# A change to a kernel

A Trainium2 kernel in Tile. Each change is traced through the code before it is run; then its result is given, and at the end why.

## The inputs

From the reference program:

~~~python
D_MODEL = 4096
BATCH = 1
SEQ = 128
DEPTH = 1
DEC_BATCH = 1
DEC_SEQ = 256
PAST_LEN = 128
GRID_W = 64
MIX_WIDTH = D_MODEL
RET_DK = 256
RET_DV = 256
RET_HEADS = D_MODEL // 512
RET_WIDTH = RET_HEADS * RET_DV
GDN_DK = 128
GDN_DV = 128
GDN_HEADS = D_MODEL // 256
GDN_WIDTH = GDN_HEADS * GDN_DV
CONV_K = 5
CHUNK = 64
ROPE_BASE = 10000.0
EPS = 1e-6
PROJ_SIZES = (RET_HEADS * RET_DK, RET_HEADS * RET_DK, RET_WIDTH, RET_WIDTH,
              GDN_HEADS * GDN_DK * 2 + GDN_WIDTH, GDN_WIDTH,
              GDN_HEADS, GDN_HEADS, GDN_HEADS, GDN_HEADS)
PROJ_DIM = sum(PROJ_SIZES)
kernel_name = "hybrid_retention_gdn_diffusion_step"
_first_inputs = setup_inputs
_narrow_inputs = setup_inputs
~~~

The reference program's inputs, by name, type and shape:

~~~text
x_prompt: float32 [1, 128, 4096]
x_sample: float32 [1, 256, 4096]
state_ret_fwd: float32 [1, 1, 8, 256, 256]
state_ret_bwd: float32 [1, 1, 8, 256, 256]
state_gdn_fwd: float32 [1, 1, 16, 128, 128]
state_gdn_bwd: float32 [1, 1, 16, 128, 128]
c: float32 [1, 4096]
c_ctx: float32 [4096]
w_ada: float32 [1, 4096, 12288]
b_ada: float32 [1, 12288]
norm_w: float32 [1, 4096]
w_in: float32 [1, 4096, 16448]
ret_decay_fwd: float32 [1, 8]
ret_decay_bwd: float32 [1, 8]
conv_w: float32 [1, 5, 6144]
gdn_a_log_fwd: float32 [1, 16]
gdn_a_log_bwd: float32 [1, 16]
gdn_dt_bias_fwd: float32 [1, 16]
gdn_dt_bias_bwd: float32 [1, 16]
gdn_norm_w: float32 [1, 128]
w_out: float32 [1, 4096, 4096]
final_norm_w: float32 [4096]
~~~

## The kernel

This version passes the check below. Parts that the changes do not touch are left out, as marked.

~~~python
from contextlib import ExitStack
import concourse.bass as bass
import concourse.tile as tile
from concourse import mybir
from concourse._compat import with_exitstack
F32 = mybir.dt.float32
F32R = mybir.dt.float32r
AF = mybir.ActivationFunctionType
ALU = mybir.AluOpType
AX = mybir.AxisListType
PSUM = bass.MemoryType.PSUM
DRAM = bass.MemoryType.DRAM
D = 4096
NK = 32
T = 384
EPS = 1e-6
NEG = -1e30
C_ID, C_TF, C_TB, C_NF, C_NB, C_ONE, C_SEL = 0, 128, 256, 384, 512, 640, 768
C_N = 770
R_ROPE, R_D, R_T = 0, 512, 896
R_N = 902
SEGS = ((0, 128), (128, 384))
SIZES = (2, 2, 2, 2, 4, 4, 4, 4, 4, 4)
LENT = (9, 13, 17, 21)
FIRST = (0, 1, 2, 3) + LENT
STAGES = (tuple((g, 0, 2) for g in FIRST),
# ... lines 27 to 34 left out
TAIL = 8
ADA_RING = 5
RAW_LIVE = 8
SLOT = 1000.0
PRE = 5
RING = 5
RAW_RING = 4
PACE = 1.4
CG = 166e3
CR = 45e3
COST = {"gates": 35e3, "gdn": CG, "ret": CR}
FMIN = 0.5
FLOOR = 600.0
GATE = 1500
FMAX = 1.0
MARGIN = 1200.0
MIN_SLOT = 500.0
AHEAD = 5
LAST = 10
XLEAD = 4
LEAD = 3
WAIT1 = 5000
WAIT2 = 8000
@with_exitstack
def hybrid_step(ctx: ExitStack, tc: tile.TileContext, x_prompt, x_sample, state_ret_fwd, state_ret_bwd,
                state_gdn_fwd, state_gdn_bwd, c, c_ctx, w_ada, b_ada, norm_w, w_in, ret_decay_fwd,
                ret_decay_bwd, conv_w, gdn_a_log_fwd, gdn_a_log_bwd, gdn_dt_bias_fwd, gdn_dt_bias_bwd,
                gdn_norm_w, w_out, final_norm_w, consts, rconsts, y_prompt, y_sample, new_ret_fwd,
                new_ret_bwd, new_gdn_fwd, new_gdn_bwd):
    nc = tc.nc
    V, A, G, PE, SP = nc.vector, nc.scalar, nc.gpsimd, nc.tensor, nc.sync
    ctx.enter_context(tc.manual_schedule())
    x_unit = [x_prompt[0], x_sample[0, 0:128], x_sample[0, 128:256]]
    y_unit = [y_prompt[0], y_sample[0, 0:128], y_sample[0, 128:256]]
    w_ada, w_in, w_out = w_ada[0], w_in[0], w_out[0]
    s_ret = (state_ret_fwd[0, 0], state_ret_bwd[0, 0])
    s_gdn = (state_gdn_fwd[0, 0], state_gdn_bwd[0, 0])
    n_ret = (new_ret_fwd[0, 0], new_ret_bwd[0, 0])
    n_gdn = (new_gdn_fwd[0, 0], new_gdn_bwd[0, 0])
    const = ctx.enter_context(tc.tile_pool(name="const", bufs=1))
    upool = ctx.enter_context(tc.tile_pool(name="upool", bufs=1))
    wpool = ctx.enter_context(tc.tile_pool(name="wpool", bufs=2))
    dpool = ctx.enter_context(tc.tile_pool(name="dpool", bufs=1, space=DRAM))
    ps_main = ctx.enter_context(tc.tile_pool(name="ps_main", bufs=1, space=PSUM))
    uh, ul = [None] * (NK // 2), [None] * (NK // 2)
    def pair(part, m, dtype=F32R):
        return upool.tile([128, 2, T], dtype, tag=f"{part}{m}", name=f"{part}{m}")
    def high(k):
        return uh[k // 2][:, k % 2]
    def low(k):
        return ul[k // 2][:, k % 2]
    ident = const.tile([128, 128], F32, name="ident")
    half_c = const.tile([128, 2, 12], F32, name="half_c")
    mid_ctx = ExitStack()
    mid = mid_ctx.enter_context(tc.tile_pool(name="mid", bufs=1))
    rawp = mid_ctx.enter_context(tc.tile_pool(name="rawp", bufs=1))
    neg = mid.tile([128, 2, 128], F32, name="neg")
    cw = mid.tile([128, 240], F32, name="cw")
    gnw = mid.tile([128, 1], F32, name="gnw")
    cst = mid.tile([128, 2 * NK + 32], F32, name="cst")
    sel = mid.tile([128, 2], F32, name="sel")
    rcon = mid.tile([128, R_N], F32, name="rcon")
    gt_beta = mid.tile([128, 2, 16, 3], F32, name="gt_beta")
    gt_ngc = mid.tile([128, 2, 16, 3], F32, name="gt_ngc")
    gt_eg = mid.tile([128, 2, 16, 3], F32, name="gt_eg")
    gt_neg = mid.tile([128, 2, 16, 3], F32, name="gt_neg")
    gt_egt = mid.tile([128, 2, 16, 3], F32, name="gt_egt")
    gt_ket = mid.tile([128, 2, 16, 3], F32, name="gt_ket")
    lgam = mid.tile([128, 2, 8], F32, name="lgam")
    rq_dec = mid.tile([128, 2, 2, 8], F32, name="rq_dec")
    rk_dec = mid.tile([128, 2, 8], F32, name="rk_dec")
    G.memset(half_c[:, 0], -0.5)
    G.memset(half_c[:, 1], 0.5)
    def power(out, x, plus):
        n = 1
        for v in x.shape[1:]:
            n *= v
        e = half_c[:, plus, 0:n]
        if len(x.shape) == 3:
            e = e.rearrange("p (a b) -> p a b", a=x.shape[1])
        elif len(x.shape) == 4:
            e = e.rearrange("p (a b c) -> p a b c", a=x.shape[1], b=x.shape[2])
        G.tensor_tensor(out, x, e, op=ALU.pow)
    d_part = dpool.tile([32, 128, 4 * T], F32, name="d_part")
    d_gc = dpool.tile([96, 128], F32, name="d_gc")
    d_m = [dpool.tile([48, 1024], F32, name=f"d_m{i}") for i in range(2)]
    d_x = [dpool.tile([48, 1024], F32, name=f"d_x{i}") for i in range(2)]
    d_mix = [dpool.tile([128, T], F32, name=f"d_mix{i}") for i in range(NK)]
    d_gate = dpool.tile([2, D], F32, name="d_gate")
    bg_list = []
    urgent = []
    clock = {"next": 0.0, "now": 0.0}
    left, due = {}, {}
    def pace(tag, ns):
        base = -ns if ns and ns < 0 else (SLOT if ns is None else max(MIN_SLOT, PACE * ns))
        if tag[0] not in COST:
            return base
        left[tag] = left.get(tag, COST[tag[0]]) - base
        if ns and ns < 0:
            return base
        kind, p = tag
        rem, end = max(left[tag], base), tag
        if kind != "gdn" and p < 7:
            rem, end = rem + COST["gdn"], ("gdn", p + 1)
        return max(FLOOR, base * min(FMAX, max(FMIN, (due[end] - clock["now"] - MARGIN) / rem)))
    def bg_step():
        while urgent:
            try:
                return pace(("urgent", 0), next(urgent[0]))
            except StopIteration:
                urgent.pop(0)
        while bg_list:
            tag, job = bg_list[0]
            try:
                return pace(tag, next(job))
            except StopIteration:
                bg_list.pop(0)
        return SLOT
    def bg_drain(tag=None):
        while bg_list and (tag is None or any(t == tag for t, _ in bg_list)):
            bg_step()
    def slot(ns):
        clock["now"] += ns
        clock["next"] -= ns
        if clock["next"] <= 0:
            clock["next"] = max(clock["next"], -SLOT) + bg_step()
    def load_piece(src, chunks, k0, nk, ring=None):
        shape = [128, nk, len(chunks), chunks[0][1]]
        if ring:
            raw = ring(shape)
        else:
            raw = wpool.tile(shape, F32, tag="raw", name="raw", bufs=RAW_RING)
        for i, (c0, cn) in enumerate(chunks):
            SP.dma_start(out=raw[:, :, i, :],
                         in_=src[k0 * 128:(k0 + nk) * 128, c0:c0 + cn].rearrange("(k p) n -> p k n", p=128))
        return raw
    def split_tile(raw, shape, place=None):
        if place:
            h, lo = place
        else:
            h = wpool.tile(shape, F32R, tag="wh", name="wh", bufs=RING)
            lo = wpool.tile(shape, F32R, tag="wl", name="wl", bufs=RING)
        A.copy(h, raw)
        V.tensor_tensor(lo, raw, h.bitcast(F32), op=ALU.subtract)
        return h, lo
    class Gemm:
        slots = 1920.0
        def __init__(self, kind, src, chunks, ks, done, pre=None, rows=None):
            self.kind, self.src, self.chunks, self.done, self.pre = kind, src, chunks, done, pre
            self.ks = ks
            self.rows = rows or (lambda k: k)
            self.ps = self.ps_alloc = self.raw = None
            self.batch, self.lend = 2, None
            self.hold = []
            self.pieces = [(self, i) for i in range(len(ks))]
        def prepare(self, i):
            if i % 2 == 0:
                self.raw = load_piece(self.src, self.chunks, self.rows(self.ks[i]), min(2, len(self.ks) - i))
            return split_tile(self.raw[:, i % 2], [128, 2, 256], self.lend and self.lend(i))
        def compute(self, i, hl):
            if self.ps is None:
                if self.ps_alloc:
                    self.ps = [self.ps_alloc(n) for n in range(3)]
                else:
                    if self.kind == "T":
                        while urgent:
                            bg_step()
                    shape, m = ([128, T], 4) if self.kind == "T" else ([128, 512], 3)
                    self.ps = [ps_main.tile(shape, F32, tag=f"mm{n}", name=f"mm{n}") for n in range(m)]
            if self.pre and i + PRE >= len(self.ks):
                self.pre()
                self.pre = None
            self.hold.append((i, hl))
            end = len(self.ks) - 1
            if i < end and (i == 0 or i > end - self.batch):
                return 1 if self.lend and self.lend(i) else 0
            for n, ps in enumerate(self.ps):
                for m, (h, lo) in self.hold:
                    k = self.ks[m]
                    st, sp = m == 0, m == end
                    if self.kind == "T":
                        wh = h[:, n // 2, (n % 2) * 128:(n % 2) * 128 + 128]
                        wl = lo[:, n // 2, (n % 2) * 128:(n % 2) * 128 + 128]
                        PE.matmul(ps, wh, high(k), start=st, stop=False)
                        PE.matmul(ps, wh, low(k), start=False, stop=False)
                        PE.matmul(ps, wl, high(k), start=False, stop=sp)
                        slot(3 * 160)
                    else:
                        a, b = high(k)[:, n * 128:n * 128 + 128], low(k)[:, n * 128:n * 128 + 128]
                        PE.matmul(ps, a, h, start=st, stop=False)
                        PE.matmul(ps, a, lo, start=False, stop=False)
                        PE.matmul(ps, b, h, start=False, stop=sp)
                        slot(3 * 213)
                if i == end:
                    self.done(n, ps)
            n = len([m for m, _ in self.hold if m == i or not (self.lend and self.lend(m))])
            self.hold = []
            return n
    class Gates:
        slots = 0.0
        def __init__(self, done):
            self.done = done
            self.ps = None
            self.pieces = [(self, i) for i in range(0, NK, 8)]
        def prepare(self, i):
            raw = load_piece(w_in, [(16384, 64)], i, 8)
            return split_tile(raw[:, :, 0], [128, 8, 64])
        def compute(self, i, hl):
            h, lo = hl
            if self.ps is None:
                self.ps = ps_main.tile([64, T], F32, tag="mm3", name="gps")
            for j in range(8):
                k = i + j
                PE.matmul(self.ps, h[:, j], high(k), start=(k == 0), stop=False)
                PE.matmul(self.ps, h[:, j], low(k), start=False, stop=False)
                PE.matmul(self.ps, lo[:, j], high(k), start=False, stop=(k == NK - 1))
            if i + 8 == NK:
                self.done(self.ps)
            return 1
    class Ada:
        slots = 450.0
        def __init__(self, c0, width, ps_alloc, done, ring=None):
            self.c0, self.width, self.ps_alloc, self.done, self.ring = c0, width, ps_alloc, done, ring
            self.ps = None
            self.pieces = [(self, i) for i in range(0, width // 256 * NK, 4)]
        def prepare(self, i):
            return load_piece(w_ada, [(self.c0 + 256 * (i // NK), 256)], i % NK, 4, self.ring)
        def compute(self, i, raw):
            if self.ps is None:
                self.ps = self.ps_alloc()
            cs = slice(256 * (i // NK), 256 * (i // NK) + 256)
            for q in range(4):
                k = i % NK + q
                PE.matmul(self.ps[32 * q:32 * q + 32, cs], cst[:, 2 * k:2 * k + 32], raw[:, q, 0],
                          start=(k < 4), stop=(k >= NK - 4), tile_position=(0, 32 * q))
            slot(450)
            if i + 4 == self.width // 256 * NK:
                self.done(self.ps)
            return 1
    class Do:
        slots = 0.0
        def __init__(self, fn, wall=False):
            self.fn, self.wall = fn, wall
            self.pieces = [(self, 0)]
        def prepare(self, i):
            return None
        def compute(self, i, hl):
            self.fn()
            return 1
    dues = {}
    def run_pieces(pieces):
        t = 0.0
        for obj, i in pieces:
            if (id(obj), i) in dues:
                due[dues[id(obj), i]] = t
            t += obj.slots
        ready, nxt = {}, 0
        out = {"do": 0, "ada": 0, "w": 0}
        room = {"do": len(pieces), "ada": ADA_RING - 1, "w": RING - 1}
        kind = lambda o: "do" if isinstance(o, Do) else ("ada" if isinstance(o, Ada) and o.ring else "w")
        for idx, (obj, i) in enumerate(pieces):
            while nxt < len(pieces) and (nxt <= idx or not getattr(pieces[nxt - 1][0], "wall", False) and out[kind(pieces[nxt][0])] < room[kind(pieces[nxt][0])]):
                o, j = pieces[nxt]
                ready[nxt] = o.prepare(j)
                out[kind(o)] += 1
                nxt += 1
            out[kind(obj)] -= obj.compute(i, ready.pop(idx))
    st_ctx = ExitStack()
    st = st_ctx.enter_context(tc.tile_pool(name="st", bufs=1))
    ps_st = st_ctx.enter_context(tc.tile_pool(name="ps_st", bufs=2, space=PSUM))
    con = st.tile([128, C_N], F32, tag="spill", name="con", bufs=2)
    boot = st.tile([64, 4, 128], F32, tag="spill", name="boot", bufs=2)
    crow = boot[:, 0]
    SP.dma_start(out=con, in_=consts)
    SP.dma_start(out=crow[0:32], in_=c_ctx.rearrange("(k p) -> k p", p=128))
    SP.dma_start(out=crow[32:64], in_=c[0].rearrange("(k p) -> k p", p=128))
    V.tensor_copy(ident, con[:, C_ID:C_ID + 128])
    V.tensor_copy(neg.rearrange("p d s -> p (d s)"), con[:, C_NF:C_NF + 256])
    V.tensor_copy(sel, con[:, C_SEL:C_SEL + 2])
    def psb():
        return ps_st.tile([128, 512], F32, tag="s", name="s")
    ps = psb()
    PE.transpose(ps[:, 0:64], crow, ident[0:64, 0:64])
    G.memset(cst[:, 2 * NK:], 0.0)
    A.activation(cst[:, 0:2 * NK].rearrange("p (k b) -> p b k", b=2), ps[:, 0:64].rearrange("p (b k) -> p b k", b=2), AF.Silu)
    brow, nrow, grow = boot[:, 1], boot[0:32, 2], boot[0:1, 3]
    vrow = st.tile([120, 2, 128], F32, tag="u32", name="vrow", bufs=2)
    G.dma_start(out=brow, in_=b_ada[0, 0:2 * D].rearrange("(k p) -> k p", p=128))
    G.dma_start(out=nrow, in_=norm_w[0].rearrange("(k p) -> k p", p=128))
    G.dma_start(out=grow, in_=gdn_norm_w[0:1, :])
    for i in range(2):
        n0 = 120 * i
        G.dma_start(out=vrow[:, i], in_=conv_w[0].rearrange("t (n p) -> (t n) p", p=128)[n0:n0 + 120])
    bT = st.tile([128, 64], F32, name="bT")
    nT = st.tile([128, 32], F32, name="nT")
    ps = psb()
# ... lines 331 to 339 left out
    ring = lambda shape: st.tile(shape, F32, tag="adar", name="adar", bufs=ADA_RING)
    sx = st.tile([128, 3, NK // 2], F32, name="sx")
    ss = st.tile([128, 3], F32, name="ssx")
    rx = st.tile([128, 3], F32, name="rx")
    xs = [pair("uh", m, F32).rearrange("p k (n c) -> p k n c", n=3) for m in range(NK // 2)]
    def xload(m):
        for n in range(3):
            xv = xs[m][:, :, n]
            SP.dma_start(out=xv, in_=x_unit[n][:, 256 * m:256 * m + 256].rearrange("p (k c) -> p k c", c=128))
            junk = st.tile([128, 2, 128], F32, tag="u32" if n < 2 else "asb", name="junk", bufs=2)
            if n < 2:
                A.activation(junk, xv, AF.Square, accum_out=sx[:, n, m:m + 1])
            else:
                V.tensor_tensor(junk, xv, xv, op=ALU.mult)
                V.tensor_reduce(sx[:, n, m:m + 1], junk, axis=AX.XY, op=ALU.add)
    def xnorm():
        V.tensor_reduce(ss, sx, axis=AX.X, op=ALU.add)
        V.tensor_scalar(ss, ss, scalar1=1.0 / D, scalar2=EPS, op0=ALU.mult, op1=ALU.add)
        power(rx, ss, 0)
        xscale(0)
        G.dma_start(out=rcon, in_=rconsts)
    shT = st.tile([128, NK, 2], F32, name="shT")
    mT = st.tile([128, NK, 2], F32, name="mT")
    bounds = [sum(SIZES[:i]) for i in range(len(SIZES) + 1)]
    def ada_done(s, which):
        k0, nk = bounds[s], SIZES[s]
        def done(ps):
            sb = st.tile([128, 512], F32, tag="asb", name="asb", bufs=2)
            A.copy(sb[:, 0:128 * nk], ps[:, 0:128 * nk])
            bg_list.append((("u", s), fin(sb)))
            if which:
                bg_list.append((("u", s), uprep(s)))
        def fin(sb):
            yield 1000
            p2 = psb()
            for q in range(nk):
                PE.transpose(p2[:, 128 * q:128 * q + 128], sb[:, 128 * q:128 * q + 128], ident)
            yield
            p2v = p2[:, 0:128 * nk].rearrange("p (q g b) -> p q b g", g=4, b=32)[:, :, 0:2]
            bb = bT[:, 32 * which + k0:32 * which + k0 + nk].unsqueeze(2).to_broadcast([128, nk, 2])
            out = (mT if which else shT)[:, k0:k0 + nk]
            V.tensor_reduce(out, p2v, axis=AX.X, op=ALU.add)
            V.tensor_tensor(out, out, bb, op=ALU.add)
            if which:
                V.scalar_tensor_tensor(out=out, in0=out, scalar=1.0,
                                       in1=nT[:, k0:k0 + nk].unsqueeze(2).to_broadcast([128, nk, 2]),
                                       op0=ALU.add, op1=ALU.mult)
        return done
    def xscale(s):
        for m in range(bounds[s] // 2, bounds[s + 1] // 2):
            for n in range(3):
                V.tensor_scalar(xs[m][:, :, n], xs[m][:, :, n], scalar1=rx[:, n:n + 1], scalar2=None, op0=ALU.mult)
    def uprep(s):
        for m in range(bounds[s] // 2, bounds[s + 1] // 2):
# ... lines 394 to 401 left out
            for j, ps in enumerate(pk):
                k = 2 * m + j
                u32 = st.tile([128, T], F32, tag="u32", name="u32", bufs=2)
# ... lines 405 to 412 left out
    groups = []
# ... lines 414 to 421 left out
    live = []
    def new_raw(owner):
        while len(live) >= RAW_LIVE:
            bg_drain(live[0])
            assert live[0] != owner
            o = live[0]
            while live and live[0] == o:
                live.pop(0)
        live.append(owner)
        return rawp.tile([128, 768], F32, tag="raw", name="rawt", bufs=RAW_LIVE)
    def part_done(g, first, k1):
        if g >= 4 and g not in LENT:
            return (spill_done(g, groups[g][0]),)
        pre, done = sum_done(g, None if first else "sbuf", False)
        if g in LENT:
            def pre():
                if first:
                    kept[g] = [pair("ul", NK // 2 - 2 * LENT.index(g) - 1 - i, F32).rearrange("p k t -> p (k t)")
                               for i in range(2)]
            if k1 == max(b for st in STAGES for h, _, b in st if h == g):
                add = done
                def done(n, ps):
                    add(n, ps)
                    if n == (3 if groups[g][0] == "T" else 2):
                        for i in range(2):
                            G.dma_start(out=d_part[g][:, 768 * i:768 * i + 768], in_=kept[g][i])
        return done, pre
    def sum_done(g, partial, last):
        kind, own, rt = groups[g][0], owner(g), rts[g // 2]
        def pre():
            if partial != "sbuf":
                kept[g] = [new_raw(own) for _ in range(2)]
            if partial == "dram":
                for i in range(2):
                    G.dma_start(out=kept[g][i], in_=d_part[g][:, 768 * i:768 * i + 768])
        def done(n, ps):
            box = kept[g]
            if kind == "T":
                t = box[n // 2][:, T * (n % 2):T * (n % 2) + T]
                if partial:
                    V.tensor_tensor(t, ps, t, op=ALU.add)
                else:
                    A.copy(t, ps)
            else:
                for i in range(2):
                    t = box[i][:, 256 * n:256 * n + 256]
                    if partial:
                        V.tensor_tensor(t, ps[:, 256 * i:256 * i + 256], t, op=ALU.add)
                    else:
                        (A.copy if i else V.tensor_copy)(t, ps[:, 256 * i:256 * i + 256])
            if last and n == (3 if kind == "T" else 2):
                for i, nm in enumerate("vz" if g % 2 else ("qk" if own[0] == "ret" else "kq")):
                    rt[nm] = box[i]
                if g % 2 == 0:
                    bg_list.append((own, gdn(own[1], rt) if own[0] == "gdn" else ret(own[1], rt)))
        return pre, done
    def spill_done(g, kind):
        box = {}
        def done(n, ps):
            if n == 0:
                box["t"] = st.tile([128, 4 * T], F32, tag="spill", name="spill", bufs=2)
            t = box["t"]
            if kind == "T":
                (A.copy if n % 2 else V.tensor_copy)(t[:, T * n:T * n + T], ps)
            else:
                for i in range(2):
                    o = 768 * i + 256 * n
                    (A.copy if i else V.tensor_copy)(t[:, o:o + 256], ps[:, 256 * i:256 * i + 256])
            if n == (3 if kind == "T" else 2):
                G.dma_start(out=d_part[g], in_=t)
        return done
    def interleave(a, b):
        out = []
        ia = ib = 0
        while ia < len(a) or ib < len(b):
            if ib >= len(b) or (ia < len(a) and ia * len(b) <= ib * len(a)):
                out.append(a[ia])
                ia += 1
            else:
                out.append(b[ib])
                ib += 1
        return out
    def ada_units(ada):
        return [ada[i:i + 2] for i in range(0, len(ada), 2)]
    def flat(units):
        return [p for u in units for p in (u if isinstance(u, list) else [u])]
    def ada_pieces(s):
        ps = [Ada(128 * bounds[s] + D * w, 128 * SIZES[s], lambda: ps_st.tile([128, 512], F32, tag="ada", name="ada"),
                  ada_done(s, w), ring) for w in range(2)]
        return ps[0].pieces + ps[1].pieces
# ... lines 512 to 515 left out
    pieces = xl[:XLEAD] + interleave(ada_pieces(0), xl[XLEAD:])
    ahead = ada_pieces(1)
    reached = {}
    for s, segs in enumerate(STAGES):
        gp = []
        for g, k0, k1 in segs:
# ... lines 522 to 530 left out
    def bank():
        return ps_bg.tile([128, 512], F32, tag="bg", name="bg")
    def conv(dst, x, ct):
        w = lambda t: cw[:, 48 * t + ct:48 * t + ct + 1]
        A.activation(dst, x, AF.Copy, scale=w(2))
        for t in (0, 1, 3, 4):
            o = t - 2
            for a, b in SEGS:
                lo, hi = max(a, a - o), min(b, b - o)
                V.scalar_tensor_tensor(out=dst[:, lo:hi], in0=x[:, lo + o:hi + o], scalar=w(t),
                                       in1=dst[:, lo:hi], op0=ALU.mult, op1=ALU.add)
            yield 650
    def softplus(x, y, s, ac):
        V.tensor_scalar(y, x, scalar1=-1.0, scalar2=None, op0=ALU.mult)
        V.tensor_tensor(y, y, x, op=ALU.min)
        A.activation(y, y, AF.Exp)
        yield 500
        V.tensor_scalar(s, y, scalar1=2.0, scalar2=None, op0=ALU.add)
        V.reciprocal(s, s)
        yield 1200
        V.tensor_tensor(s, s, y, op=ALU.mult)
        V.tensor_tensor(y, s, s, op=ALU.mult)
        V.tensor_scalar(ac, y, scalar1=2.0 / 17.0, scalar2=2.0 / 15.0, op0=ALU.mult, op1=ALU.add)
# ... lines 554 to 558 left out
        V.tensor_tensor(ac, ac, s, op=ALU.mult)
        V.tensor_scalar(x, x, scalar1=0.0, scalar2=None, op0=ALU.max)
        V.tensor_tensor(x, x, ac, op=ALU.add)
        yield 900
    def gates(graw):
        sh = [128, 2, 16, 3]
        gall = mx.tile([128, 4, 96], F32, tag="S", name="gall", bufs=2)
        ga, t1, t2, t3 = (gall[:, i].rearrange("p (d h n) -> p d h n", d=2, h=16) for i in range(4))
        con = mx.tile([128, 3, 128], F32, tag="acc", name="con2", bufs=2)
        par = mx.tile([128, 5, 16], F32, tag="d15", name="par", bufs=2)
        G.dma_start(out=con[:, 0:2], in_=consts[:, C_TF:C_TF + 256].rearrange("p (a b) -> p a b", a=2))
        G.dma_start(out=con[:, 2], in_=consts[:, C_ONE:C_ONE + 128])
# ... lines 571 to 577 left out
        ps = bank()
# ... lines 579 to 585 left out
        V.tensor_scalar(alog, alog, scalar1=-1.0, scalar2=None, op0=ALU.mult)
        yield
        yield from softplus(ga, t1, t2, t3)
        V.tensor_tensor(ga, ga, alog.unsqueeze(3).to_broadcast(sh), op=ALU.mult)
        yield
        yield
        ps = bank()
# ... lines 593 to 600 left out
        V.tensor_scalar(fl(gt_ngc), gc, scalar1=-1.0, scalar2=None, op0=ALU.mult)
# ... lines 602 to 605 left out
        V.tensor_scalar(fl(gt_neg), fl(gt_eg), scalar1=-1.0, scalar2=None, op0=ALU.mult)
        yield 1500
        ps = bank()
        PE.transpose(ps[0:96, 0:128], gc, ident)
        yield
        gT = mx.tile([96, 128], F32, tag="d15", name="gT", bufs=2)
        V.tensor_copy(gT, ps[0:96, 0:128])
        G.dma_start(out=d_gc, in_=gT)
        yield
        V.tensor_scalar(lgam, rdec, scalar1=-1.0, scalar2=None, op0=ALU.mult)
        r1, r2, r3 = (gall[:, i, 0:16].rearrange("p (d h) -> p d h", d=2) for i in (1, 2, 3))
        yield from softplus(lgam, r1, r2, r3)
        V.tensor_scalar(lgam, lgam, scalar1=-1.0, scalar2=None, op0=ALU.mult)
# ... lines 619 to 627 left out
        V.tensor_scalar(rq_dec, rq_dec, scalar1=1.0 / 16.0, scalar2=None, op0=ALU.mult)
    def u3(ap):
        return ap.rearrange("p (n t) -> p n t", n=3)
    def gdn(p, rt):
# ... lines 632 to 636 left out
        S = []
        for i, h in enumerate(heads):
            t = mx.tile([128, 2, T], F32, tag="gr", name="gr", bufs=2)
            G.dma_start(out=t, in_=d_gc.rearrange("(d h n) t -> h d (n t)", d=2, h=16)[h].partition_broadcast(128))
            gr.append(t)
            t = mx.tile([128, 2, 2, 128], F32, tag="S", name="S", bufs=2)
# ... lines 643 to 645 left out
        for x, base in ((kT, 16), (qT, 0)):
            acc = [mx.tile([128, T], F32, tag="acc", name="acc", bufs=2) for _ in range(2)]
# ... lines 648 to 653 left out
        ss = mx.tile([128, 2, 2, 3], F32, tag="ss", name="ss")
        rs = mx.tile([128, 2, 2, 3], F32, tag="rs", name="rs")
        nk = mx.tile([128, 2, 3], F32, tag="nk", name="nk")
        r2 = mx.tile([128, 2, 3], F32, tag="r2", name="r2")
        nb = mx.tile([128, 2, 2, 3], F32, tag="nb", name="nb")
        br = mx.tile([128, 2, 2, 3], F32, tag="br", name="br")
        kts = mx.tile([128, 2, 2, 3], F32, tag="kts", name="kts")
        cq = mx.tile([128, 2, 3], F32, tag="cq", name="cq")
# ... lines 662 to 676 left out
        V.tensor_scalar(ss, ss, scalar1=EPS, scalar2=None, op0=ALU.add)
# ... lines 678 to 689 left out
        for i in range(2):
            t = mx.tile([128, 4, 128], F32, tag="kt", name="kt", bufs=2)
# ... lines 692 to 699 left out
        U = mx.tile([128, 2, 6, 128], F32, tag="U", name="U")
# ... lines 701 to 721 left out
        dd = mx.tile([128, 12, 32], F32, tag="d15", name="dd", bufs=2)
# ... lines 723 to 732 left out
        M = mx.tile([128, 32, 32], F32, tag="M", name="M")
        G.dma_start(out=M[0:48].rearrange("p i j -> p (i j)"), in_=dm)
        yield
        tmp = mx.tile([128, 1024], F32, tag="tmp", name="tmp")
# ... lines 737 to 744 left out
        G.dma_start(out=dx, in_=M[0:48].rearrange("p i j -> p (i j)"))
# ... lines 746 to 771 left out
        P1 = mx.tile([128, 6, 32], F32, tag="d15", name="P1", bufs=2)
# ... lines 773 to 804 left out
        P2 = mx.tile([128, 6, 64], F32, tag="d15", name="P2", bufs=2)
# ... lines 806 to 822 left out
        acc = [mx.tile([128, T], F32, tag="acc", name="acc", bufs=2) for _ in range(2)]
# ... lines 824 to 841 left out
        wk = [mx.tile([128, 8, 128], F32, tag=tg, name="wk") for tg in ("M", "tmp")]
# ... lines 843 to 905 left out
        for i, h in enumerate(heads):
            o = mx.tile([128, 3, 128], F32, tag="d15", name="o", bufs=2)
# ... lines 908 to 917 left out
        c2 = mx.tile([128, 2, 3], F32, tag="c2", name="c2")
        V.tensor_tensor(c2, cq, cq, op=ALU.mult)
        V.tensor_tensor(c2, c2, ss[:, 0], op=ALU.mult)
        V.tensor_scalar(c2, c2, scalar1=1.0 / 128.0, scalar2=EPS, op0=ALU.mult, op1=ALU.add)
        power(c2, c2, 0)
        V.tensor_tensor(c2, c2, cq, op=ALU.mult)
# ... lines 924 to 936 left out
    def ret(h, rt):
        q, k = (rt[x].rearrange("p (n c) -> p n c", n=3) for x in "qk")
        S = mx.tile([128, 2, 2, 256], F32, tag="M", name="Sr")
        for d in range(2):
            G.dma_start(out=S[:, :, d], in_=s_ret[d][h].rearrange("(a p) v -> p a v", p=128))
        W = mx.tile([128, 1536], F32, tag="U", name="Wr")
        PT, Dm = W[:, 0:640], W[:, 640:1024]
        dif, Db = rcon[:, R_D:R_D + 384], W[:, 1024:1408]
        V.tensor_scalar(Dm, dif, scalar1=0.0, scalar2=lgam[:, 0, h:h + 1], op0=ALU.max, op1=ALU.mult)
        V.tensor_scalar(Db, dif, scalar1=0.0, scalar2=lgam[:, 1, h:h + 1], op0=ALU.min, op1=ALU.mult)
        yield 600
        V.tensor_tensor(Dm, Dm, Db, op=ALU.subtract)
# ... lines 949 to 952 left out
        for x in (q, k):
# ... lines 954 to 956 left out
            t = mx.tile([128, 4, 2, 2, 64], F32, tag="tmp", name="rt")
# ... lines 958 to 968 left out
        for nm, x in (("q", q), ("k", k)):
            t = mx.tile([128, 2, T], F32, tag="gr", name="qkT", bufs=2)
            for a in range(2):
# ... lines 972 to 974 left out
                yield
                (A.copy if a else V.tensor_copy)(t[:, a], ps[:, 0:T])
            tt[nm] = t
        kd = mx.tile([128, 2, 256], F32, tag="kt", name="kd", bufs=2)
# ... lines 979 to 990 left out
        for o, ps, dc in ((0, b1[:, 0:128], 128), (128, b1[:, 128:384], 128), (384, b2[:, 0:256], 0)):
# ... lines 992 to 995 left out
        for n in (1, 2):
            ps = bank()
            for a in range(2):
                PE.matmul(ps, qT[:, a, 128 * n:128 * n + 128], S[:, a].rearrange("p d v -> p (d v)"), start=(a == 0), stop=(a == 1))
            pq.append(ps)
            yield
        while "v" not in rt:
            yield
        v, gz = (rt[x].rearrange("p (n c) -> p n c", n=3) for x in "vz")
        A.activation(rt["z"], rt["z"], AF.Silu)
        b1, b2 = bank(), bank()
        PE.matmul(b1[:, 0:256], PT[:, 0:128], v[:, 0], start=True, stop=True)
        PE.matmul(b1[:, 256:512], PT[:, 128:256], v[:, 1], start=True, stop=False)
        PE.matmul(b1[:, 256:512], PT[:, 384:512], v[:, 2], start=False, stop=True)
        PE.matmul(b2[:, 0:256], PT[:, 256:384], v[:, 1], start=True, stop=False)
        PE.matmul(b2[:, 0:256], PT[:, 512:640], v[:, 2], start=False, stop=True)
        yield
        o = [mx.tile([128, 2, 256], F32, tag="S", name="o_r", bufs=2) for _ in range(2)]
        ov = [o[0][:, 0], o[0][:, 1], o[1][:, 0]]
        A.copy(o[0], b1.rearrange("p (n c) -> p n c", n=2))
        A.copy(o[1][:, 0], b2[:, 0:256])
        for n in (1, 2):
            for d in range(2):
# ... lines 1019 to 1021 left out
        ss = mx.tile([128, 3], F32, tag="ss", name="ssr")
        for n in range(3):
            A.activation(Db[:, 0:256], ov[n], AF.Square, accum_out=ss[:, n:n + 1])
        V.tensor_scalar(ss, ss, scalar1=1.0 / 256.0, scalar2=EPS, op0=ALU.mult, op1=ALU.add)
        power(ss, ss, 0)
        yield
        so = mx.tile([128, 2, 2, 256], F32, tag="tmp", name="so_r")
        for d in range(2):
            ps = bank()
            for a in range(2):
                PE.matmul(ps[:, 256 * a:256 * a + 256], kd[:, d, 128 * a:128 * a + 128], v[:, 0], start=True, stop=True)
            yield
            A.copy(so[:, d], ps.rearrange("p (a c) -> p a c", a=2))
            G.dma_start(out=n_ret[d][h].rearrange("(a p) v -> p a v", p=128), in_=so[:, d])
        for n in range(3):
# ... lines 1037 to 1039 left out
        for a in range(2):
            ps = bank()
            for n in range(3):
                PE.transpose(ps[:, 128 * n:128 * n + 128], ov[n][:, 128 * a:128 * a + 128], ident)
            yield
            t = rt["q"][:, T * a:T * a + T]
            (A.copy if a else V.tensor_copy)(t, ps[:, 0:T])
            G.dma_start(out=d_mix[2 * h + a], in_=t)
        yield
    def gate_done(i):
        def done(ps):
            sb = [mx.tile([128, T], F32, tag="gsb", name="gsb", bufs=2)[:, 0:256] for _ in range(2)]
            for j in range(2):
                A.copy(sb[j], ps[:, 256 * j:256 * j + 256])
            urgent.append(fin(ps, sb))
        def fin(ps, sb):
            yield GATE
            for j in range(2):
                PE.matmul(ps[0:2, 256 * j:256 * j + 256], sel, sb[j], start=True, stop=True)
            yield
            c0 = 512 * i
            for j in range(2):
                G.dma_start(out=sb[j][0:2], in_=b_ada[0, 2 * D + c0 + 256 * j:2 * D + c0 + 256 * j + 256].partition_broadcast(2))
            yield 2000
            for j in range(2):
                V.tensor_tensor(sb[j][0:2], ps[0:2, 256 * j:256 * j + 256], sb[j][0:2], op=ALU.add)
                G.dma_start(out=d_gate[:, c0 + 256 * j:c0 + 256 * j + 256], in_=sb[j][0:2])
        return done
    def gates_done(ps):
        graw = mx.tile([64, T], F32, tag="acc", name="graw", bufs=2)
        V.tensor_copy(graw, ps)
        bg_list.append((("gates", -1), gates(graw)))
    mx = ps_bg = x64 = None
    mx_ctx = ExitStack()
    def open_mixers():
        nonlocal mx, ps_bg, x64
        bg_drain()
        st_ctx.close()
        mx = mx_ctx.enter_context(tc.tile_pool(name="mx", bufs=1))
        ps_bg = mx_ctx.enter_context(tc.tile_pool(name="ps_bg", bufs=4, space=PSUM))
        x64 = [mx.tile([128, 6, 64], F32, name=f"x64_{d}") for d in range(2)]
        G.memset(x64[0][0:32, :, 32:64], 0.0)
        G.memset(x64[1][96:128, :, 0:32], 0.0)
    pieces += Do(open_mixers).pieces + Gates(gates_done).pieces
    ada_q = []
    for i in range(8):
        ada_q += Ada(2 * D + 512 * i, 512, lambda: ps_main.tile([128, 512], F32, tag="mm3", name="adg"), gate_done(i)).pieces
    for g, (kind, chunks) in enumerate(groups):
        k0 = reached.get(g, 0)
        pre, done = sum_done(g, ("dram" if g >= 4 else "sbuf") if k0 else None, True)
        gm = Gemm(kind, w_in, chunks, list(range(k0, NK)), done, pre)
        if g % 4 == 0 and g:
            dues[id(gm), max(0, len(gm.pieces) - PRE)] = ("gdn", g // 4 - 1)
        if kind == "T":
            pieces += gm.pieces
        else:
            n, rest = len(gm.pieces), 0
            if g % 2:
                rest = min(8, n // 2)
                cnt = len(ada_q) - 16 * (7 - g // 4)
            else:
                cnt = min(16, max(0, 16 * n // (n + NK - reached.get(g + 1, 0) - 8)))
            pieces += gm.pieces[:LEAD] + interleave(gm.pieces[LEAD:n - rest], ada_q[:cnt]) + gm.pieces[n - rest:]
            ada_q = ada_q[cnt:]
    assert not ada_q
    rowk = [(2 * (j // 4) if j % 4 >= 2 else 16 + 2 * (j // 4)) + j % 2 for j in range(NK)]
    mixl = {}
    def mix_load(j):
        bg_drain(("ret" if j // 2 % 2 else "gdn", j // 4))
        while urgent:
            bg_step()
        mixl[j] = mx.tile([128, T], F32, tag="gsb", name="mixl", bufs=2)
        G.dma_start(out=mixl[j], in_=d_mix[rowk[j]])
    def mix_put(j):
        A.copy(high(j), mixl[j])
        V.tensor_tensor(low(j), mixl[j], high(j).bitcast(F32), op=ALU.subtract)
    oc = {}
    def open_out():
        bg_drain()
        mx_ctx.close()
        mid_ctx.close()
        oc["sb"] = ctx.enter_context(tc.tile_pool(name="op", bufs=1))
        oc["ps"] = ctx.enter_context(tc.tile_pool(name="ps_out", bufs=1, space=PSUM))
        oc["hw"] = oc["sb"].tile([128, 3, D], F32, name="hw")
        oc["sq"] = oc["sb"].tile([128, 3, 8], F32, name="sq")
        oc["rstd"] = oc["sb"].tile([128, 3], F32, name="rstd")
    def final(n):
        hw, r = oc["hw"], oc["rstd"][:, n:n + 1]
        V.tensor_reduce(r, oc["sq"][:, n], axis=AX.X, op=ALU.add)
        V.tensor_scalar(r, r, scalar1=1.0 / D, scalar2=EPS, op0=ALU.mult, op1=ALU.add)
        power(r, r, 0)
# ... lines 1131 to 1140 left out
    def out_done(c0):
        box = {}
        cs = slice(c0, c0 + 512)
        def pre():
            if not oc:
                open_out()
            bg_drain(("out", c0 - 512))
            op = oc["sb"]
            box["x"] = op.tile([128, 3, 512], F32, tag="xo", name="xo", bufs=1)
            box["g"] = op.tile([128, 2, 512], F32, tag="go", name="go")
            box["w"] = op.tile([128, 512], F32, tag="wo", name="wo")
            G.dma_start(out=box["g"], in_=d_gate[:, cs].partition_broadcast(128))
            G.dma_start(out=box["w"], in_=final_norm_w[cs].partition_broadcast(128))
            for m in range(3):
                G.dma_start(out=box["x"][:, m], in_=x_unit[m][:, cs])
        def done(n, ps):
            bg_list.append((("out", c0), rest(n, ps)))
        def rest(n, ps):
            yield
            t = oc["sb"].tile([128, 512], F32, tag="to", name="to", bufs=3)
            V.tensor_tensor(t, ps, box["g"][:, min(n, 1)], op=ALU.mult)
            yield
            V.tensor_tensor(t, t, box["x"][:, n], op=ALU.add)
            yield
            V.tensor_tensor(oc["hw"][:, n, cs], t, box["w"], op=ALU.mult)
            A.activation(t, t, AF.Square, accum_out=oc["sq"][:, n, c0 // 512:c0 // 512 + 1])
            yield
            if c0 + 512 == D:
                yield from final(n)
        return pre, done
    def place(i):
        m = i - NK + LAST
        return m >= 0 and [t[m].rearrange("p k t -> p (k t)")[:, 0:512].rearrange("p (a b) -> p a b", a=2)
                           for t in (uh, ul)]
    for i in range(8):
        pre, done = out_done(512 * i)
        gm = Gemm("N", w_out, [(512 * i, 256), (512 * i + 256, 256)], list(range(NK)), done, pre,
                  rows=lambda k: rowk[k])
        if i % 2:
            gm.ps_alloc = lambda n: oc["ps"].tile([128, 512], F32, tag=f"o{n}", name=f"o{n}")
        if i == 7:
            gm.batch, gm.lend = LAST, place
        if i == 0:
            dues[id(gm), 27 - AHEAD] = ("gdn", 7)
            dues[id(gm), 29 - AHEAD] = ("ret", 7)
            seq = pieces[-AHEAD:] + gm.pieces
            del pieces[-AHEAD:]
            for j, piece in enumerate(seq):
                for m, fn in ((j - 2, mix_put), (j, mix_load)):
                    if 0 <= m < NK:
                        pieces += Do(lambda m=m, fn=fn: fn(m)).pieces
                pieces.append(piece)
        else:
            pieces += gm.pieces
    run_pieces(pieces)
    bg_drain()
_INS = ["x_prompt", "x_sample", "state_ret_fwd", "state_ret_bwd", "state_gdn_fwd", "state_gdn_bwd", "c", "c_ctx",
        "w_ada", "b_ada", "norm_w", "w_in", "ret_decay_fwd", "ret_decay_bwd", "conv_w", "gdn_a_log_fwd",
        "gdn_a_log_bwd", "gdn_dt_bias_fwd", "gdn_dt_bias_bwd", "gdn_norm_w", "w_out", "final_norm_w"]
_OUTS = [(1, 128, 4096), (1, 256, 4096), (1, 1, 8, 256, 256), (1, 1, 8, 256, 256), (1, 1, 16, 128, 128),
         (1, 1, 16, 128, 128)]
def _consts():
# ... lines 1203 to 1205 left out
    tb = np.ascontiguousarray(tf.T)
    sel = (i[:, None] % 32 == np.arange(2)[None, :]).astype(np.float32)
    neg = lambda m: np.where(m > 0, 0.0, NEG).astype(np.float32)
    con = np.concatenate([np.eye(128, dtype=np.float32), tf, tb, neg(tf), neg(tb), np.ones((128, 128), np.float32), sel], axis=1)
    f = np.float32
    inv = (f(10000.0) ** (-np.arange(64, dtype=f) / f(64))).astype(f)
# ... lines 1212 to 1217 left out
    rcon = np.concatenate([rope, d, cols], axis=1).astype(f)
    return np.ascontiguousarray(con), np.ascontiguousarray(rcon)
def kernel(**inputs):
    import numpy as _np
# ... lines 1222 to 1226 left out
    arrays, args = {}, []
    con, rcon = _consts()
    named = [(n, _np.ascontiguousarray(inputs[n])) for n in _INS] + [("consts", con), ("rconsts", rcon)]
    for name, a in named:
        arrays[f"in_{name}_dram"] = a
        args.append(nc.dram_tensor(f"in_{name}_dram", a.shape, _mybir.dt.from_np(a.dtype), kind="ExternalInput").ap())
    for i, shape in enumerate(_OUTS):
        args.append(nc.dram_tensor(f"out_{i}_dram", shape, F32, kind="ExternalOutput").ap())
    with _tile.TileContext(nc) as tc:
        hybrid_step(tc, *args)
    r = _run(nc, [arrays], core_ids=[0])
    return tuple(r.results[0][f"out_{i}_dram"] for i in range(len(_OUTS)))
~~~

## The check

Each version is built for the chip and then run in the instruction-level simulator with its race detector on. The run must end, and the outputs must be finite and agree with the reference within bounds. A version can fail by a data race, a semaphore race, a deadlock, NaN or inf, wrong values, a read of memory that it has not written, or a refusal by the build. The simulator fills memory that was never written with NaN and refuses most reads of bytes that still belong to an earlier tile. Tile gives a tile its slot at its first write; tiles of one tag take their slots in the order in which the code first writes them, while other ready work may be reordered; a deadlock over slots is found when the kernel is built.

## Change 1, to the kernel above

~~~diff
--- before.py
+++ after.py
@@ -53,6 +53,8 @@
 LAST = 10
 XLEAD = 4
 LEAD = 3
+GATE_W = 384
+GATE_END = 10
 WAIT1 = 5000
 WAIT2 = 8000
 @with_exitstack
@@ -85,14 +87,14 @@
         return ul[k // 2][:, k % 2]
     ident = const.tile([128, 128], F32, name="ident")
     half_c = const.tile([128, 2, 12], F32, name="half_c")
+    ones = const.tile([128, 32], F32, name="ones")
+    cst = const.tile([128, 2 * NK + 32], F32, name="cst")
     mid_ctx = ExitStack()
     mid = mid_ctx.enter_context(tc.tile_pool(name="mid", bufs=1))
     rawp = mid_ctx.enter_context(tc.tile_pool(name="rawp", bufs=1))
     neg = mid.tile([128, 2, 128], F32, name="neg")
     cw = mid.tile([128, 240], F32, name="cw")
     gnw = mid.tile([128, 1], F32, name="gnw")
-    cst = mid.tile([128, 2 * NK + 32], F32, name="cst")
-    sel = mid.tile([128, 2], F32, name="sel")
     rcon = mid.tile([128, R_N], F32, name="rcon")
     gt_beta = mid.tile([128, 2, 16, 3], F32, name="gt_beta")
     gt_ngc = mid.tile([128, 2, 16, 3], F32, name="gt_ngc")
@@ -103,6 +105,7 @@
     lgam = mid.tile([128, 2, 8], F32, name="lgam")
     rq_dec = mid.tile([128, 2, 2, 8], F32, name="rq_dec")
     rk_dec = mid.tile([128, 2, 8], F32, name="rk_dec")
+    G.memset(ones, 1.0)
     G.memset(half_c[:, 0], -0.5)
     G.memset(half_c[:, 1], 0.5)
     def power(out, x, plus):
@@ -158,6 +161,7 @@
         clock["next"] -= ns
         if clock["next"] <= 0:
             clock["next"] = max(clock["next"], -SLOT) + bg_step()
+    oc = {}
     def load_piece(src, chunks, k0, nk, ring=None):
         shape = [128, nk, len(chunks), chunks[0][1]]
         if ring:
@@ -168,6 +172,7 @@
             SP.dma_start(out=raw[:, :, i, :],
                          in_=src[k0 * 128:(k0 + nk) * 128, c0:c0 + cn].rearrange("(k p) n -> p k n", p=128))
         return raw
+    later = []
     def split_tile(raw, shape, place=None):
         if place:
             h, lo = place
@@ -176,6 +181,8 @@
             lo = wpool.tile(shape, F32R, tag="wl", name="wl", bufs=RING)
         A.copy(h, raw)
         V.tensor_tensor(lo, raw, h.bitcast(F32), op=ALU.subtract)
+        if later:
+            later.pop(0)()
         return h, lo
     class Gemm:
         slots = 1920.0
@@ -253,7 +260,7 @@
             return 1
     class Ada:
         slots = 450.0
-        def __init__(self, c0, width, ps_alloc, done, ring=None):
+        def __init__(self, c0, width, ps_alloc, done, ring):
             self.c0, self.width, self.ps_alloc, self.done, self.ring = c0, width, ps_alloc, done, ring
             self.ps = None
             self.pieces = [(self, i) for i in range(0, width // 256 * NK, 4)]
@@ -271,6 +278,53 @@
             if i + 4 == self.width // 256 * NK:
                 self.done(self.ps)
             return 1
+    class GateSum:
+        slots = 0.0
+        def __init__(self, c0, width):
+            self.c0, self.width = c0, width
+            self.pieces = [(self, i) for i in range(0, NK, 2)]
+        def prepare(self, i):
+            raw = load_piece(w_ada, [(2 * D + self.c0, self.width)], i, 2)
+            if i == 0:
+                while urgent:
+                    bg_step()
+                tag = (lambda v: f"ga{v}") if oc else (lambda v: "gsb")
+                self.acc = [(oc["sb"] if oc else mx).tile([128, T], F32, tag=tag(v), name="gacc", bufs=1 if oc else 2)
+                            for v in range(2)]
+            def add(q):
+                for v, acc in enumerate(self.acc):
+                    a, w = acc[:, 0:self.width], cst[:, 2 * (i + q) + v:2 * (i + q) + v + 1]
+                    if i + q == 0:
+                        V.tensor_scalar(a, raw[:, q, 0], scalar1=w, scalar2=None, op0=ALU.mult)
+                    else:
+                        V.scalar_tensor_tensor(out=a, in0=raw[:, q, 0], scalar=w, in1=a, op0=ALU.mult, op1=ALU.add)
+            while later:
+                later.pop(0)()
+            add(0)
+            if i + 2 < NK:
+                later.append(lambda: add(1))
+            else:
+                add(1)
+        def compute(self, i, hl):
+            if i + 2 == NK:
+                urgent.append(self.fin())
+            return 1
+        def fin(self):
+            n, sb = self.width // 2, self.acc[0]
+            parts = [(32 * q, q // 2, n * (q % 2)) for q in range(4)]
+            yield GATE
+            ps = ps_main.tile([128, T // 2], F32, tag="mm3", name="gsum")
+            for r, v, o in parts:
+                PE.matmul(ps[r:r + 32, 0:n], ones, self.acc[v][:, o:o + n], start=True, stop=True, tile_position=(0, r))
+            yield
+            for r, v, o in parts:
+                c0 = 2 * D + self.c0 + o
+                G.dma_start(out=sb[r:r + 32, 0:n], in_=b_ada[0, c0:c0 + n].partition_broadcast(32))
+            yield 2000
+            V.tensor_tensor(sb[:, 0:n], ps[:, 0:n], sb[:, 0:n], op=ALU.add)
+            for r, v, o in parts:
+                G.dma_start(out=d_gate[v:v + 1, self.c0 + o:self.c0 + o + n], in_=sb[r:r + 1, 0:n])
+            clock["gate"] = self.c0 + self.width
     class Do:
         slots = 0.0
         def __init__(self, fn, wall=False):
@@ -291,7 +345,7 @@
         ready, nxt = {}, 0
         out = {"do": 0, "ada": 0, "w": 0}
         room = {"do": len(pieces), "ada": ADA_RING - 1, "w": RING - 1}
-        kind = lambda o: "do" if isinstance(o, Do) else ("ada" if isinstance(o, Ada) and o.ring else "w")
+        kind = lambda o: "do" if isinstance(o, (Do, GateSum)) else ("ada" if isinstance(o, Ada) else "w")
         for idx, (obj, i) in enumerate(pieces):
             while nxt < len(pieces) and (nxt <= idx or not getattr(pieces[nxt - 1][0], "wall", False) and out[kind(pieces[nxt][0])] < room[kind(pieces[nxt][0])]):
                 o, j = pieces[nxt]
@@ -310,7 +364,6 @@
     SP.dma_start(out=crow[32:64], in_=c[0].rearrange("(k p) -> k p", p=128))
     V.tensor_copy(ident, con[:, C_ID:C_ID + 128])
     V.tensor_copy(neg.rearrange("p d s -> p (d s)"), con[:, C_NF:C_NF + 256])
-    V.tensor_copy(sel, con[:, C_SEL:C_SEL + 2])
     def psb():
         return ps_st.tile([128, 512], F32, tag="s", name="s")
     ps = psb()
@@ -1046,25 +1099,6 @@
             (A.copy if a else V.tensor_copy)(t, ps[:, 0:T])
             G.dma_start(out=d_mix[2 * h + a], in_=t)
         yield
-    def gate_done(i):
-        def done(ps):
-            sb = [mx.tile([128, T], F32, tag="gsb", name="gsb", bufs=2)[:, 0:256] for _ in range(2)]
-            for j in range(2):
-                A.copy(sb[j], ps[:, 256 * j:256 * j + 256])
-            urgent.append(fin(ps, sb))
-        def fin(ps, sb):
-            yield GATE
-            for j in range(2):
-                PE.matmul(ps[0:2, 256 * j:256 * j + 256], sel, sb[j], start=True, stop=True)
-            yield
-            c0 = 512 * i
-            for j in range(2):
-                G.dma_start(out=sb[j][0:2], in_=b_ada[0, 2 * D + c0 + 256 * j:2 * D + c0 + 256 * j + 256].partition_broadcast(2))
-            yield 2000
-            for j in range(2):
-                V.tensor_tensor(sb[j][0:2], ps[0:2, 256 * j:256 * j + 256], sb[j][0:2], op=ALU.add)
-                G.dma_start(out=d_gate[:, c0 + 256 * j:c0 + 256 * j + 256], in_=sb[j][0:2])
-        return done
     def gates_done(ps):
         graw = mx.tile([64, T], F32, tag="acc", name="graw", bufs=2)
         V.tensor_copy(graw, ps)
@@ -1081,27 +1115,20 @@
         G.memset(x64[0][0:32, :, 32:64], 0.0)
         G.memset(x64[1][96:128, :, 0:32], 0.0)
     pieces += Do(open_mixers).pieces + Gates(gates_done).pieces
-    ada_q = []
-    for i in range(8):
-        ada_q += Ada(2 * D + 512 * i, 512, lambda: ps_main.tile([128, 512], F32, tag="mm3", name="adg"), gate_done(i)).pieces
-    for g, (kind, chunks) in enumerate(groups):
-        k0 = reached.get(g, 0)
-        pre, done = sum_done(g, ("dram" if g >= 4 else "sbuf") if k0 else None, True)
-        gm = Gemm(kind, w_in, chunks, list(range(k0, NK)), done, pre)
-        if g % 4 == 0 and g:
-            dues[id(gm), max(0, len(gm.pieces) - PRE)] = ("gdn", g // 4 - 1)
-        if kind == "T":
-            pieces += gm.pieces
-        else:
-            n, rest = len(gm.pieces), 0
-            if g % 2:
-                rest = min(8, n // 2)
-                cnt = len(ada_q) - 16 * (7 - g // 4)
-            else:
-                cnt = min(16, max(0, 16 * n // (n + NK - reached.get(g + 1, 0) - 8)))
-            pieces += gm.pieces[:LEAD] + interleave(gm.pieces[LEAD:n - rest], ada_q[:cnt]) + gm.pieces[n - rest:]
-            ada_q = ada_q[cnt:]
-    assert not ada_q
+    gate_sums = [GateSum(c0, min(GATE_W, D - c0)).pieces for c0 in range(0, D, GATE_W)]
+    for p in range(8):
+        gp = []
+        for g in range(4 * p, 4 * p + 4):
+            kind, chunks = groups[g]
+            k0 = reached.get(g, 0)
+            pre, done = sum_done(g, ("dram" if g >= 4 else "sbuf") if k0 else None, True)
+            gm = Gemm(kind, w_in, chunks, list(range(k0, NK)), done, pre)
+            if g % 4 == 0 and g:
+                dues[id(gm), max(0, len(gm.pieces) - PRE)] = ("gdn", g // 4 - 1)
+            gp += gm.pieces
+        if p:
+            gp = gp[:LEAD] + interleave(gp[LEAD:-GATE_END], gate_sums.pop(0)) + gp[-GATE_END:]
+        pieces += gp
     rowk = [(2 * (j // 4) if j % 4 >= 2 else 16 + 2 * (j // 4)) + j % 2 for j in range(NK)]
     mixl = {}
     def mix_load(j):
@@ -1113,7 +1140,6 @@
     def mix_put(j):
         A.copy(high(j), mixl[j])
         V.tensor_tensor(low(j), mixl[j], high(j).bitcast(F32), op=ALU.subtract)
-    oc = {}
     def open_out():
         bg_drain()
         mx_ctx.close()
@@ -1146,6 +1172,7 @@
                 open_out()
             bg_drain(("out", c0 - 512))
             op = oc["sb"]
+            assert clock["gate"] >= c0 + 512
             box["x"] = op.tile([128, 3, 512], F32, tag="xo", name="xo", bufs=1)
             box["g"] = op.tile([128, 2, 512], F32, tag="go", name="go")
             box["w"] = op.tile([128, 512], F32, tag="wo", name="wo")
@@ -1172,6 +1199,7 @@
         m = i - NK + LAST
         return m >= 0 and [t[m].rearrange("p k t -> p (k t)")[:, 0:512].rearrange("p (a b) -> p a b", a=2)
                            for t in (uh, ul)]
+    behind = []
     for i in range(8):
         pre, done = out_done(512 * i)
         gm = Gemm("N", w_out, [(512 * i, 256), (512 * i + 256, 256)], list(range(NK)), done, pre,
@@ -1190,8 +1218,10 @@
                     if 0 <= m < NK:
                         pieces += Do(lambda m=m, fn=fn: fn(m)).pieces
                 pieces.append(piece)
+        elif i < 7:
+            behind += gm.pieces
         else:
-            pieces += gm.pieces
+            pieces += interleave(behind, [p for ps in gate_sums for p in ps]) + gm.pieces
     run_pieces(pieces)
     bg_drain()
 _INS = ["x_prompt", "x_sample", "state_ret_fwd", "state_ret_bwd", "state_gdn_fwd", "state_gdn_bwd", "c", "c_ctx",
~~~

### Trace

1. The hunks in order.
 - Constants: `GATE_W = 384` and `GATE_END = 10` are added.
 - `ones` [128,32] is new and `cst` moves to `const`; `sel` goes.
 - `oc = {}` moves up; `later` is a new list that `split_tile` pops once per call.
 - `Ada` now requires `ring`.
 - `GateSum` is new. It loads two k rows of `w_ada` per piece into tag `raw`. It accumulates on VectorE into two `[128, T]` tiles: tag `gsb` (mx, bufs 2) or `ga0`/`ga1` (op, bufs 1). `fin` sums partitions with `ones` into tag `mm3` and writes `d_gate`.
 - `run_pieces` counts `GateSum` as kind "do".
 - `gate_done` and `ada_q` go. Seven sums sit among projections p = 1..7; the rest are interleaved with output Gemms 1..6 (`behind`).
 - `pre` asserts `clock["gate"] >= c0 + 512`.

2. Are the coverage and the assertion right? Columns start at 0, 384, ..., 3840: eleven sums, the last of width 256. Seven are popped for p = 1..7, reaching 2688. Output Gemms 0..4 need at most 2560. Four sums (64 pieces) run beside 192 `behind` pieces. `interleave` places gate piece b_k after a_{3k}, since it needs `ia*64 > ib*192`. The tail sums therefore end at b15 (after a45), b31 (after a93), b47 (after a141) and b63 (after a189). Gemm 5's `pre` comes at a155 and needs 3072, Gemm 6's at a187 and needs 3584, and Gemm 7's comes after all of `behind`. In code order the values come in time.

3. Is the arithmetic right? For v = 0 and 1 the scalar is `cst[:, 2*(i+q)+v]`, the silu column for row k = i+q and batch v, matching the stationary order formerly used. `parts` gives (0,0,0), (32,0,n), (64,1,0), (96,1,n). `ones` replicates each column sum over 32 partitions. The bias overwrites `acc[0]` after the matmuls have read it, and Tile orders that write. Row r goes to `d_gate[v, c0+o]`. Width 256 gives n = 128. The four matmuls write one bank in four different quadrants, so each one's start flag clears only its own quadrant's bits; the Trainium skill's PSUM page says the zero region is the bank by the quadrants written. All have K = 128, hence one row tile. This closes.

4. Who writes the new names first? `ones` is memset before use. `cst` is written in the boot section as before, now in a pool that outlives `mid_ctx.close()`, which the tail sums need. `sel` has no reader left in the printed lines. The VectorE operands are SBUF fp32 with [128,1] scalars, and `fin` reads only one PSUM operand. These are legal.

5. Does `mm3` collide with an open T Gemm? A T Gemm drains `urgent` when it starts. A sum's last piece comes ahead of the final ten pieces of `gp`, in an N group. The former code placed gate pieces in the odd group of the last projection and only when its kind was not "T". N Gemms use mm0..mm2. The group list itself is left out; no fault follows from the printed lines.

6. Are the `gsb` tiles of p = 1..7 free when the next sum takes them? A sum's last piece is followed by at least ten projection pieces and then `LEAD` = 3 more before the next sum's first piece. The lookahead is at most four "w" pieces. So `compute` of piece i = 30 has already appended `fin`, and `while urgent: bg_step()` in `prepare` finishes it before the new tiles are written. `mix_load` drains `urgent` too. This closes.

7. Does the tail choose the right pool? `open_out` runs in Gemm 0's `pre` at i = 27. The lookahead then holds pieces 27..30, out["w"] = 4. Gemm 1's first piece, and b0 after it, are prepared only at piece 29. `oc` is filled by then, so `ga0`/`ga1` are used.

8. Are `ga0`/`ga1` (bufs = 1) free when the second tail sum begins? The order is a44, a45, b15, a46, a47, a48, b16, a49. At a44 the prepared "w" pieces are a44..a47, so out["w"] = 4 and a48 is blocked. After a44's compute the count is 3. At a45 the loop prepares a48, making it 4. The next piece is b16, of kind "do": `out["do"] < room["do"]` with room `len(pieces)`, so it is prepared in the same pass. a45 is piece 13 of Gemm 2, and no held pair alters the count there.

9. Thus `prepare(0)` of the second sum runs before `compute(30)` of the first. Only that compute executes `urgent.append(self.fin())`. At b16's prepare the first sum's `fin` is not in `urgent`, so `while urgent` cannot drain it. New tiles with tags `ga0` and `ga1` are made, and `add(0)` emits `V.tensor_scalar(a, raw...)` as their first write. The first sum's accumulators still have unissued accessors: the four matmuls, the four bias DMAs, and `V.tensor_tensor(sb, ps, sb)`.

10. What happens to the slot? With one buffer per tag the new first write must wait for release of the old tile, which depends on all its accessors. For `ga0` one accessor is the later `V.tensor_tensor`, on the same VectorE stream. The kernel is under `tc.manual_schedule()`, and its own drains before reuse suit code order per engine. In code order the write at the head waits for an instruction behind it. A cycle over slots follows.

11. Could reordering avoid it? If the scheduler freely hoisted `fin` above the new first write, no data dependence would forbid it, since `fin` needs only the old accumulators, `ones` and `mm3`. What `manual_schedule` permits is not printed, so this is the remaining doubt. The same overlap recurs at b31/b32 and b47/b48.

12. Forecast: values, assertion and operand rules hold. The riskiest access is the first write of the second tail sum's `ga0` tile, issued before the first sum's `fin`. With one slot and code order this should be a slot deadlock found at the build.

Verdict before the run: it deadlocks (chance of passing: 17 in 100).

### Result

The version deadlocked.

~~~text
DeadlockException: Deadlock detected!
Tile gacc_27295 (needed by I-27297, InstTensorScalarPtr from kernel.py::298) is waiting for a slot of tag 'ga0' of pool 'op' (bufs=1); all of that tag's slots are held by gacc_26457.
Tile raw_27365 (needed by I-27366, InstDMACopy from kernel.py::172) is waiting for a slot of tag 'raw' (without tag= or offset=, a tile's tag is its name) of pool 'wpool' (bufs=4); all of that tag's slots are held by raw_27286, raw_27293, raw_27323, raw_27352.
If the tiles on a line above must be live at the same time, raise bufs= for their tag or give some of them another tag.
  line 1265, in kernel: with _tile.TileContext(nc) as tc:
~~~

## Trying a fix

Steps 8 to 10 found this fault: `gacc_27295` needs the only `ga0` slot, held by `gacc_26457`. The stall likely keeps the four `raw` slots that `raw_27365` awaits. The tail's `fin` must be queued at its last `prepare`; this needs no further SBUF.

~~~diff
--- before.py
+++ after.py
@@ -306,6 +306,8 @@
             else:
                 add(1)
+                if oc:
+                    urgent.append(self.fin())
         def compute(self, i, hl):
-            if i + 2 == NK:
+            if i + 2 == NK and not oc:
                 urgent.append(self.fin())
             return 1
~~~

Both last additions precede `fin`, and the next sum's `prepare(0)` drains `urgent` before new `ga0` and `ga1` tiles are written. Tail Gemms are of kind "N" and leave `mm3` free. Projection sums keep their later start, so no open T Gemm is newly crossed, and all of them finish before `oc` fills. The build should pass; a value, space or race fault that the deadlock hid is the remaining risk. Chance of passing: 85 in 100.

The patched version passed the check.

The run confirms that queuing the tail's `fin` at the last `prepare` ends the deadlock, and nothing more; the patched version was not run on a chip. The patch cures the fault. `compute` of a `GateSum` emits no instruction, so the patch only lets a tail sum's `fin` enter code order before that call. "must be queued at its last `prepare`" is too strong: a second slot per tag, which the message suggests, would let the next sum's tiles be written while the old ones are live, if `op` has room for it. No other printed place needs mending.

## Why change 1 failed

A slot is free for a new tile only once every accessor of the old one is done, and here, under `manual_schedule`, those accessors that are on the same engine as the new first write, VectorE, have to come earlier in code order than that write. The rule comes from the Tile model, and the message confirms the block. Before the change, `gate_done` made its `gsb` tiles and queued `fin` in `done`, which runs in `compute`; `prepare` took only ring tiles, whose number `room` bounds.

On a chip. The build stops while the instructions are being ordered, so no program exists and nothing reaches a chip.

The trace in hindsight. Steps 8 and 9 decided it, and both hold.

Step 5 is false in "in the odd group of the last projection": the former code gave `ada_q[:cnt]` to every group whose kind was not "T", with a `cnt` for even g too, in any projection.

Step 10 rested partly on a guess, that the drains "suit code order per engine", and step 11 left open whether `fin` could be hoisted. The result shows that it was not hoisted. Step 9's list of unissued accessors is incomplete: it leaves out the four `G.dma_start(out=d_gate[...], in_=sb[...])`, which read `acc[0]` last. The blocked `raw` ring was not foreseen. The one run of the patched version showed no second fault.

To carry over. When a tile is first written in a lookahead stage and a drain is meant to free the slot that it takes, check that every accessor of the slot's old tile has been issued or is queued for that drain by then. With one slot per tag the old tile is the one just before, so follow the piece order by hand at the boundary between two owners.
